# A change to a kernel

A Trainium2 kernel in raw Bass. Each change is traced through the code before it is run; then its result is given, and at the end why.

## The inputs

From the reference program:

~~~python
D_MODEL = 1024
BATCH = 1
SEQ = 512
DEPTH = 1
D_MIX = D_MODEL
D_A = D_MIX // 2
D_B = D_MIX - D_A
HEAD_A = 64
G_A = D_A // HEAD_A
HEAD_B = 64
H_B = D_B // HEAD_B
CHUNK = 128
DECAY_RANK = 64
ICLR_RANK = 64
LN_EPS = 1e-5
GN_EPS = 64e-5
ALPHA = (2 * DEPTH) ** 0.25
BETA = (8 * DEPTH) ** -0.25
N_COLS_A = 3 * D_A
N_COLS_B = 4 * D_B + DECAY_RANK + ICLR_RANK
N_COLS = N_COLS_A + N_COLS_B
DEPTH_2 = 2
CTX_LEN = 256
GRID_W = 64
N_MIXERS = 3
E_BRANCH = 2 * D_MODEL
MLA_HEADS = D_MODEL // 64
MLA_NOPE = 128
MLA_ROPE = 64
MLA_V = 128
MLA_WIDTH = MLA_HEADS * MLA_V
MLA_Q_RANK = D_MODEL // 4
MLA_KV_RANK = D_MODEL // 8
MLA_SPLITS = (MLA_Q_RANK, MLA_Q_RANK + MLA_KV_RANK, MLA_Q_RANK + MLA_KV_RANK + MLA_ROPE)
MLA_IN = MLA_Q_RANK + MLA_KV_RANK + MLA_ROPE + MLA_WIDTH
ROPE_BASE = 10000.0
Q_BLOCK = 128
S5_GROUP = 16
S5_GROUPS = E_BRANCH // S5_GROUP
S5_STATE = 64
S5_CHUNK = 128
DT_MIN = 0.001
DT_MAX = 0.1
CONV_WIDTH = 31
CONV_PAD = CONV_WIDTH // 2
def setup_inputs(seed=0):
    out = dict(first_inputs(seed))
    for name, value in second_inputs(seed + 1).items():
        if name != "x":
            out[name + "_2"] = value
    return out
def setup_inputs(seed=0):
    import zlib
    import numpy as np
    out = dict(_drawn_inputs(seed))
    spreads = {}
    factors = {'b_ada': 3.985,
     'ln_v_g': 8.0,
     'ln_v_b': 8.0,
     'b_spatial': 3.405,
     'w_up': 3.04,
     'k_k': 5.125,
     'k_a': 3.3,
     'gn_g': 7.695,
     'gn_b': 8.0,
     'ln_b': 2.761,
     'c_2': 2.767,
     'ctx_2': 8.0,
     'c_ctx_2': 8.0,
     'b_mod_2': 8.0,
     'mla_w_in_2': 2.946,
     'mla_q_norm_2': 8.0,
     'mla_kv_norm_2': 8.0,
     'mla_w_uq_2': 8.0,
     'mla_w_uk_2': 8.0,
     'mla_w_uv_2': 3.115,
     'mla_w_out_2': 3.155,
     's5_w_in_2': 4.412,
     's5_lam_re_2': 64.0,
     's5_lam_im_2': 64.0,
     's5_log_dt_2': 64.0,
     's5_b_re_2': 64.0,
     's5_b_im_2': 64.0,
     's5_c_re_2': 64.0,
     's5_c_im_2': 64.0,
     's5_d_2': 4.871,
     's5_w_glu_2': 4.421,
     's5_b_glu_2': 51.104,
     's5_w_out_2': 4.358}
    for name, (base, spread) in spreads.items():
        noise = np.random.default_rng([zlib.crc32(name.encode()), seed]).standard_normal(out[name].shape)
        drawn = base * np.exp(spread * noise) if base else spread * noise
        out[name] = __import__('jax').numpy.asarray(drawn.astype(out[name].dtype))
    for name, factor in factors.items():
        out[name] = (out[name] * factor).astype(out[name].dtype)
    return out
~~~

## The kernel

This version passes the check below. Parts that the changes do not touch are left out, as marked.

~~~python
import math
from contextlib import ExitStack
import numpy as np
import concourse.bass as bass
from concourse import mybir
ALU = mybir.AluOpType
ACT = mybir.ActivationFunctionType
AX = mybir.AxisListType
F32 = mybir.dt.float32
F32R = mybir.dt.float32r
P = 128
BANK = 512
D = 1024
KD = D // P
T = 512
CTX = 256
# ... lines 17 to 20 left out
HEAD = 64
NPAIR = D_B // P
CHUNK = 64
NCHUNK = T // CHUNK
W_IN_TILES = 29
IN_ORDER = [*range(4, 8), *range(0, 4), *range(8, W_IN_TILES)]
LEVELS = 5
# ... lines 28 to 34 left out
SOFTMAX_SCALE = (128 + 64) ** -0.5
GROUPS, STATE, GS = 128, 64, 16
PAIRS = GROUPS // 2
STEP = 8
C_LAT, C_CTX = T // STEP, CTX // STEP
C_ALL = C_CTX + C_LAT
SLOT = KD * P
RING = 6
# ... lines 43 to 49 stand in the diff
    ("c_2", KD), ("c_ctx_2", KD), ("b_mod_0", 3 * KD), ("b_mod_1", 3 * KD), ("ln_g_20", KD),
    ("ln_b_20", KD), ("ln_g_21", KD), ("ln_b_21", KD), ("q_norm", 2), ("kv_norm", 1),
# ... lines 52 to 57 left out
def constants():
    r = np.arange(P)
    row, col = r[:, None], r[None, :]
# ... lines 61 to 77 left out
    out["reset"] = np.tile((np.arange(T) % CHUNK != 0).astype(np.float32), (P, 1))
    pos = np.arange(T, dtype=np.float32)
    inv = (np.float32(10000.0) ** (-np.arange(16, dtype=np.float32) / np.float32(16))).astype(np.float32)
    ang_r = np.floor(pos / 64)[:, None] * inv
    ang_c = (pos % 64)[:, None] * inv
# ... lines 83 to 96 stand in the diff
    s += [("mla_in", i, SLOT, ("mla_in", i)) for i in range(4)]
    s += [("mla_in", i, SLOT, ("mla_in", i)) for i in range(4, 20)]
    s += [("mla_head", i, 768, ("head", i)) for i in range(HEADS)]
    s += [("mla_out", i, SLOT, ("mla_out", i)) for i in range(2 * KD)]
# ... lines 101 to 104 left out
class Count:
    def __init__(self, semaphore, table):
        self.semaphore, self.table, self.value = semaphore, table, 0
    def mark(self, *step):
        self.table[step] = (self.semaphore, self.value)
    def up(self, *step):
        self.value += 1
        if step:
            self.mark(*step)
        return self.value
def build(nc, io, known):
    stream = weight_stream()
    slot_of = {key: n for n, (_, _, _, key) in enumerate(stream)}
    memory = ExitStack()
    with memory:
        psum = memory.enter_context(nc.psum_tensor("psum", [P, 8, BANK], F32))
        pe_done = memory.enter_context(nc.semaphore("pe_done"))
        act_done = memory.enter_context(nc.semaphore("act_done"))
        dve_done = memory.enter_context(nc.semaphore("dve_done"))
        pool_done = memory.enter_context(nc.semaphore("pool_done"))
        done = {"pe": pe_done, "act": act_done, "dve": dve_done, "pool": pool_done}
        steps = {}
        pe_count, act_count = Count("pe", steps), Count("act", steps)
        dve_count, pool_count = Count("dve", steps), Count("pool", steps)
        def at(*step):
            who, count = known.get(step, ("pe", 1))
            return done[who], count
        small_loaded = memory.enter_context(nc.semaphore("small_loaded"))
        x_loaded = memory.enter_context(nc.semaphore("x_loaded"))
# ... lines 134 to 136 left out
        slot_loaded = [memory.enter_context(nc.semaphore(f"slot_loaded_{i}")) for i in range(RING)]
        s5_loaded = [memory.enter_context(nc.semaphore(f"s5_loaded_{i}")) for i in range(4)]
        lam_loaded = memory.enter_context(nc.semaphore("lam_loaded"))
        table_loaded = memory.enter_context(nc.semaphore("table_loaded"))
        lags_moved = [memory.enter_context(nc.semaphore(f"lags_moved_{i}")) for i in range(4)]
        def sb(stack, name, shape):
            return stack.enter_context(nc.sbuf_tensor(name, [P] + shape, F32))
        ring = sb(memory, "ring", [RING, SLOT])
        const = sb(memory, "const", [CONST_ROOM])
# ... lines 146 to 156 stand in the diff
                return const[:, n:n + CHUNK]
            n = MASKS.index(name)
# ... lines 159 to 164 stand in the diff
        def slot(key):
            return ring[:, slot_of[key] % RING, :]
        def tile_w(key, k, width=P):
            return slot(key)[:, k * width:(k + 1) * width]
        def need_slot(e, key):
            n = slot_of[key]
            e.wait_ge(slot_loaded[n % RING], 16 * (n // RING + 1))
        def bank(n, a=0, b=BANK):
            return psum[:, n, a:b]
        def flat(a, b):
            return psum[:, :, :].rearrange("p b n -> p (b n)")[:, a:b]
        def over(ap, n):
# ... lines 177 to 208 stand in the diff
                parts = [(flat(5 * BANK - CTX, 5 * BANK), 0, CTX), (flat(5 * BANK, 5 * BANK + T), CTX, T)]
            sums = flat(5 * BANK + T - tokens, 5 * BANK + T)
# ... lines 211 to 215 left out
                            ins = nc.tensor.matmul(o, mask("ones"), src[:, k, a:a + n],
                                                   start=(k == 0), stop=(k == KD - 1))
# ... lines 218 to 255 left out
        def split_weights(name, buffers, keys):
# ... lines 257 to 279 left out
            def pe_part(pe, u, out, values, first, last):
                pe.wait_ge(*at(name, "rest", u))
                for k in range(UNIT_K):
                    ks = slice(k * P, (k + 1) * P)
# ... lines 284 to 300 left out
        def start_dve(dve):
            for i, v in enumerate((LN_EPS, GN_EPS, NORM_EPS, 1e-12)):
                nc.vector.memset(eps[:, i:i + 1], v).then_inc(dve_done, 1)
# ... lines 304 to 351 stand in the diff
        uT = sb(gm, "uT", [4, T])
        gT = sb(gm, "gT", [4, T])
# ... lines 354 to 397 left out
        def project_dve(dve):
# ... lines 399 to 402 left out
            for i in range(17):
# ... lines 404 to 407 left out
                dst = rkvg[:, i, :] if i < 16 else wdad[:, :]
# ... lines 409 to 512 left out
        up = sb(rw, "up", [D_B])
# ... lines 514 to 537 left out
        def half(e):
            return slice(64 * e, 64 * e + 64)
# ... lines 540 to 545 left out
        def rwkv_start_dve(dve):
            nc.vector.tensor_scalar(kscale[:, 0, :], col("k_a"), -1.0, 1.0, ALU.mult, ALU.add).then_inc(dve_done, 1)
# ... lines 548 to 551 left out
        def rwkv_prep_pe(pe, q):
            if q == 0:
                pe.wait_ge(*at("tanh_wd"))
# ... lines 555 to 580 stand in the diff
                ins.then_inc(pe_done, 1)
                pe_count.up("rw", q, "turned", tt)
        def rwkv_prep_act(act, q):
# ... lines 584 to 586 left out
            nc.scalar.activation(a_cm[:, :], bank(0), ACT.Sigmoid, bias=col("w0", q)).then_inc(act_done, 1)
# ... lines 588 to 608 left out
        def rwkv_prep_dve(dve, q):
# ... lines 610 to 624 left out
            dve.wait_ge(dve_done, dve_count.up("rw", q, "G"))
            v.tensor_scalar(k_new[:, :], k_, col("k_k", q), None, ALU.mult).then_inc(dve_done, 1)
# ... lines 627 to 632 stand in the diff
            v.tensor_tensor(kk[:, :], k_new[:, :], tmp[:, :], ALU.mult).then_inc(dve_done, 1)
            dve.wait_ge(dve_done, dve_count.up())
            dve.wait_ge(*at("rw", q, "rate"))
            v.tensor_scalar(k_new[:, :], b_rate[:, :], col("k_a", q), kscale[:, 0, q:q + 1], ALU.mult, ALU.add).then_inc(dve_done, 1)
# ... lines 637 to 654 left out
            v.tensor_tensor(ke_cm[:, :], k_new[:, :], ke_cm[:, :], ALU.mult).then_inc(dve_done, 1)
# ... lines 656 to 662 stand in the diff
        def rwkv_unit_pe(pe, q):
# ... lines 664 to 692 left out
            for level in range(1, LEVELS + 1):
                last = level == LEVELS
# ... lines 695 to 713 left out
            for e in range(2):
                b = 4 * e + 1
                ZT, AKV = unit["ZT", e], unit["AKV", e]
                pe.wait_ge(*at("rw", q, "AKV_copied", e))
                pe.wait_ge(*at("rw", q, ("ZT", LEVELS), e))
                for tt in range(TT):
                    for part in range(2):
                        for odd in range(2):
                            h = half(odd)
                            src = tm[h, tt, 0, half(e)] if part == 0 else AKV[h, tt, :]
# ... lines 724 to 727 left out
            for e in range(2):
# ... lines 729 to 747 left out
                for tt in range(TT):
                    for odd in range(2):
                        rows = half(odd)
                        o = psum[half(e), 4 * odd, tt * HEAD:(tt + 1) * HEAD]
                        mm(o, W[rows, tt, 0:HEAD], tm[rows, tt, 1, half(e)], start=True, stop=True)
                    for part in range(2):
                        for odd in range(2):
                            rows = half(odd)
                            o = psum[half(e), 4 * odd, 256 + tt * HEAD:256 + (tt + 1) * HEAD]
                            lhs, rhs = ((tm[rows, tt, 1, half(e)], W[rows, tt, HEAD:P]),
                                        (tm[rows, tt, 2, half(e)], tm[rows, tt, 3, half(e)]))[part]
                            ins = mm(o, lhs, rhs, start=(part == 0), stop=(part == 1))
# ... lines 760 to 766 stand in the diff
                pe.wait_ge(*at("rw", q, "state_added", c))
                for e in range(2):
                    ins = mm(psum[half(e), 3 + 4 * odd, tt * CHUNK:(tt + 1) * CHUNK], states[half(e), c, :], r_read[half(e), cs],
# ... lines 770 to 773 left out
                if c < NCHUNK - 1:
                    for e in range(2):
                        ins = mm(psum[half(e), 5, c * HEAD:(c + 1) * HEAD], carry[half(e), c, :], states[half(e), c, :],
# ... lines 777 to 784 stand in the diff
                nc.scalar.activation(unit["AT", e][:, :, :], blocks(4 * e + 1), ACT.Copy).then_inc(act_done, 1)
                act.wait_ge(act_done, act_count.up("rw", q, "AT_copied", e))
            for level in range(1, LEVELS + 1):
                for e in range(2):
                    act.wait_ge(*at("rw", q, ("U", level), e))
                    nc.scalar.activation(unit["U", e][:, :, :], blocks(4 * e + 1), ACT.Copy).then_inc(act_done, 1)
                    act.wait_ge(act_done, act_count.up("rw", q, ("U_copied", level), e))
            for e in range(2):
                act.wait_ge(*at("rw", q, "AKV", e))
                nc.scalar.activation(unit["AKV", e][:, :, :], tt4(bank(4 * e, 0, 256)), ACT.Copy).then_inc(act_done, 1)
                act.wait_ge(act_done, act_count.up("rw", q, "AKV_copied", e))
            for e in range(2):
# ... lines 797 to 802 stand in the diff
                act.wait_ge(act_done, act_count.up("rw", q, "y_copied"))
# ... lines 804 to 814 left out
        def rwkv_unit_dve(dve, q):
# ... lines 816 to 863 left out
            for odd in range(2):
                v.tensor_tensor(carry[:, odd:NCHUNK:2, :], blocks(4 * odd), decay_eye[:, odd:NCHUNK:2, :],
                                ALU.add).then_inc(dve_done, 1)
                dve.wait_ge(dve_done, dve_count.up("rw", q, "carry"))
            for odd in range(2):
                v.tensor_copy(inject[:, odd:NCHUNK:2, :], tt4(bank(4 * odd, 256, 512))).then_inc(dve_done, 1)
# ... lines 870 to 872 left out
            for c in range(1, NCHUNK - 1):
                dve.wait_ge(*at("rw", q, "state_mm", c))
# ... lines 875 to 881 stand in the diff
                nc.tensor.matmul(bank(2 * (q % 2)), mask("block_ones"), rkvg[:, q, :], start=True, stop=True).then_inc(pe_done, 1)
                pe_count.up("gn", q, "sum")
                pe.wait_ge(*at("gn", q, "sq"))
                nc.tensor.matmul(bank(2 * (q % 2) + 1), mask("block_ones"), tmp[:, :], start=True, stop=True).then_inc(pe_done, 1)
                pe_count.up("gn", q, "ss")
        def group_norm_act(act):
            for q in range(NPAIR):
                act.wait_ge(*at("gn", q, "ss"))
                nc.scalar.activation(kk[:, :], bank(2 * (q % 2) + 1), ACT.Sqrt, bias=eps[:, 1:2], scale=1.0 / HEAD).then_inc(act_done, 1)
# ... lines 891 to 964 left out
        NPD = 2 * PAIRS
        power = sb(layers, "power", [2, NPD, STEP + 1])
        b_factor = sb(layers, "b_factor", [2, NPD])
        decay8 = sb(layers, "decay8", [NPD])
# ... lines 969 to 1016 left out
                        ins = nc.tensor.matmul(o, mask("ones"), sq3[:, 0, a:a + n], start=True, stop=True)
# ... lines 1018 to 1024 left out
                            ins = nc.tensor.matmul(o, mask("ones"), (sq3[:, 1, a:a + n], h2q[:, a:a + n])[i],
                                                   start=(i == 0), stop=(i == 1))
# ... lines 1027 to 1061 left out
            def tt(o, a, b, op):
                v.tensor_tensor(o, a, b, op).then_inc(dve_done, 1)
                dve.wait_ge(dve_done, dve_count.up())
# ... lines 1065 to 1442 left out
        s5 = ExitStack()
        TILE_PAIRS = PAIRS // KE
        TPD = 2 * TILE_PAIRS
        bc = sb(s5, "bc", [4, TPD, GS])
        b_bar = sb(s5, "b_bar", [2, 2, TPD, GS])
        b_bar_split = sb(s5, "b_bar_split", [2, TPD, 2, GS])
        c_pow = sb(s5, "c_pow", [2, 2, TPD, STEP + 1, GS])
# ... lines 1450 to 1457 stand in the diff
        skip = sb(s5, "skip", [PAIRS])
        eye = sb(s5, "eye", [GS])
        u_tm = ctxT[:, :, :].rearrange("p k t -> p (k t)").rearrange("p (b g s i) -> p b g s i", b=2, s=STEP, i=GS)
        b_bar = const[:, CONST_ROOM - 2 * TPD * GS:CONST_ROOM].rearrange("p (r t i) -> p r t i", r=2, i=GS)
        lags = const[:, 4 * P:4 * P + 2 * 4 * 240].rearrange("p (b g n) -> p b g n", b=2, n=240)
        mod_c, mod_s, zs = (dve_tmp[:, i * 4 * C_ALL:(i + 1) * 4 * C_ALL].rearrange("p (d r c) -> p d r c", d=2, r=2)
                            for i in range(3))
        def s5_start_dve(dve):
            v = nc.vector
            for k in range(KD):
                v.tensor_scalar(h3[:, k, :, 0:C_CTX], ctxT[:, k, :].rearrange("p (c s) -> p s c", s=STEP),
                                mods[1][:, KD + k, 0:1], mods[1][:, k, 0:1], ALU.mult, ALU.add).then_inc(dve_done, 1)
                dve.wait_ge(dve_done, dve_count.up())
# ... lines 1471 to 1476 stand in the diff
            dve.wait_ge(dve_done, dve_count.up())
        def tile_cols(m):
            return slice(m * TPD, (m + 1) * TPD)
        def b_bar_pool(pool, m):
            def tt(o, a, b, op, *key):
                nc.gpsimd.tensor_tensor(o, a, b, op).then_inc(pool_done, 1)
                pool.wait_ge(pool_done, pool_count.up(*key))
# ... lines 1484 to 1494 left out
        def b_pow_pool(pool, m):
            def tt(o, a, b, op, *key):
                nc.gpsimd.tensor_tensor(o, a, b, op).then_inc(pool_done, 1)
                pool.wait_ge(pool_done, pool_count.up(*key))
# ... lines 1499 to 1501 left out
            part = pool_tmp[:, :].rearrange("p (t s i) -> p t s i", t=TILE_PAIRS, s=STEP)
# ... lines 1503 to 1513 left out
        def c_pow_dve(dve, m, i):
# ... lines 1515 to 1522 left out
            part = dve_tmp[:, :].rearrange("p (t s i) -> p t s i", t=TPD, s=n)
# ... lines 1524 to 1580 left out
        def u_act(act, m, hf):
# ... lines 1582 to 1586 left out
            src = psum[0:C_ALL, hf, :].rearrange("p (s g i) -> p g s i", s=4, i=GS)
# ... lines 1588 to 1590 left out
        def b_split_act(act, m):
# ... lines 1592 to 1596 left out
            for e in range(2):
                nc.scalar.activation(b_bar_split[:, :, :, e, :], b_bar, ACT.Copy,
                                     scale=mask("block_ones")[:, 64 * e:64 * e + 1]).then_inc(act_done, 1)
# ... lines 1600 to 1617 left out
        def lags_dve(dve, m):
            if m >= KE:
                return
            rows = slice(0, 2 * GS)
            for hf in range(2):
# ... lines 1623 to 1625 left out
                src = psum[rows, 4, :].rearrange("p (g n) -> p g n", g=2)[:, :, 0:240]
# ... lines 1627 to 1637 left out
        def turn_pe(pe, n):
            m, pair = divmod(n, TILE_PAIRS)
# ... lines 1640 to 1656 left out
            for e in range(2):
                src = u_tm[0:C_ALL, m % 2, 2 * pair + e, :, :].rearrange("p s i -> p (s i)")
# ... lines 1659 to 1661 left out
        def turn_act(act, n):
            if n >= PAIRS:
                return
            act.wait_ge(*at("s5", "b_turned", n))
# ... lines 1666 to 1682 stand in the diff
            pe.wait_ge(*at("s5", "u_t", n))
            if n >= 1:
                pe.wait_ge(*at("s5", "x_read", n - 1))
            for d in range(2):
                for ri in range(2):
# ... lines 1688 to 1694 stand in the diff
            v = nc.vector
            m, pair = divmod(n, TILE_PAIRS)
            def tt(o, a, b, op, *key):
                v.tensor_tensor(o, a, b, op).then_inc(dve_done, 1)
                dve.wait_ge(dve_done, dve_count.up(*key))
            x = bank(6, 0, 4 * C_ALL).rearrange("p (d r c) -> p d r c", d=2, r=2)
# ... lines 1701 to 1725 stand in the diff
            if n >= 1:
                pe.wait_ge(*at("s5", "y_tm", n - 1))
# ... lines 1728 to 1739 stand in the diff
        def y_act(act, n):
            m, pair = divmod(n, TILE_PAIRS)
# ... lines 1742 to 1744 left out
            for e in range(2):
                g = 2 * pair + e
                nc.scalar.activation(y_tm[0:C_LAT, :, g * GS:(g + 1) * GS],
                                     psum[0:C_LAT, 5 + 2 * e, 0:P].rearrange("p (t i) -> p t i", i=GS), ACT.Copy).then_inc(act_done, 1)
# ... lines 1749 to 1783 left out
        def s5_act(act):
            u_act(act, 0, 0)
# ... lines 1786 to 1795 stand in the diff
                        u_act(act, m + 1, 0)
                    if pair == 2:
# ... lines 1798 to 1942 left out
        def output_sync(sp):
            for k in range(KD):
                sp.wait_ge(*at("ln3", "out", k))
                sp.dma_start(io["out"][:, k, :], z3[:, k, :]).then_inc(stored, 16)
            sp.wait_ge(stored, 16 * KD)
# ... lines 1948 to 1963 stand in the diff
                        sp.dma_start(up[64 * e2:64 * e2 + 64, :], io["up"][64 * e2:64 * e2 + 64, :]).then_inc(gmlp_loaded, 16)
                if n == slot_of[("mla_in", 4)]:
                    sp.wait_ge(*at("end", "first_block", "dve"))
                    sp.wait_ge(*at("end", "first_block", "pe"))
                    sp.wait_ge(*at("end", "first_block", "act"))
                    sp.dma_start(ctxT[:, :, :], io["ctxT"]).then_inc(ctx_loaded, 16)
                    sp.dma_start(lam, io["lam"]).then_inc(lam_loaded, 16)
# ... lines 1971 to 1978 left out
                        sp.wait_ge(*at("s5", "b_bar", tile))
                        sp.wait_ge(*at("s5", "c_pow", tile))
                        sp.dma_start(bc[:, :, :, :], io["bc"][tile + 1]).then_inc(table_loaded, 16)
                    sp.wait_ge(*at("s5", "lag", tile))
# ... lines 1983 to 1987 left out
                        sp.wait_ge(*at("s5", "y", TILE_PAIRS * (tile - 1) - 1))
# ... lines 1989 to 2051 left out
        def _(dve):
# ... lines 2053 to 2080 left out
            glu_dve(dve)
            s5_out_dve(dve)
# ... lines 2083 to 2088 stand in the diff
            for q in range(NPAIR):
                rwkv_unit_pool(pool, q)
            phase_end(pool, pool_count, "rwkv")
# ... lines 2092 to 2109 left out
    return np.concatenate([w, b, a, d, c], axis=-1)
# ... lines 2111 to 2127 left out
    o["w_ada"] = tiles(i["w_ada"], KD)
# ... lines 2129 to 2156 left out
OUT_SHAPE = (P, KD, T)
def program(nc, shapes, known):
    io = {name: nc.dram_tensor(f"in_{name}", shape, F32, kind="ExternalInput").ap() for name, shape in shapes.items()}
    io["lags"] = nc.dram_tensor("lags", (2, GS, 8, 240), F32, kind="Internal").ap()
    io["out"] = nc.dram_tensor("outT", OUT_SHAPE, F32, kind="ExternalOutput").ap()
# ... lines 2162 to 2173 left out
~~~

## The check

Each version is built for the chip and then run in the instruction-level simulator with its race detector on. The run must end, and the outputs must be finite and agree with the reference within bounds. A version can fail by a data race, a semaphore race, a deadlock, NaN or inf, wrong values, a read of memory that it has not written, or a refusal by the build. The simulator fills memory that was never written with NaN and refuses most reads of bytes that still belong to an earlier tile. The race detector takes semaphore waits and drains, with what follows from them, as order. Queue order serves between TensorE's matmuls and transposes, except in the row-tile case below; on another engine it does not order a compute instruction's write after an earlier compute instruction's read, whatever the distance. It also counts as data races, when nothing orders them, two engines on one PSUM bank and 32-partition quadrant, reads included; two matmuls from different row tiles of one tiling mode into one bank and quadrant; and two Pool instructions in which different Q7 cores both read or both write the same 16 partitions, the cores being counted from each operand's start partition. A wait on an engine's compute instruction covers its earlier compute instructions. Most reads of SBUF or PSUM bytes last written under another tensor's name are refused, padding included.

## Change 1, to the kernel above

~~~diff
--- before.py
+++ after.py
@@ -43,7 +43,7 @@
 MASKS = ["ident", "ones", "block_ones", "dup"]
 CHUNK_MASKS = ["diag2_lower", "diag2_upper", "incl_upper", "strict_upper",
                "level1", "level2", "level3", "level4", "level5"]
-TABLES = {"reset": T, "rope": T}
+TABLES = {"reset": T, "rope": T, "pick": 8}
 COLUMNS = [
     ("c", KD), ("b_ada", 3 * KD), ("mu_b", 17), ("w0", NPAIR), ("a0", NPAIR), ("k_k", NPAIR),
     ("k_a", NPAIR), ("r_k", NPAIR), ("gn_g", NPAIR), ("gn_b", NPAIR), ("ln_g", KD), ("ln_b", KD),
@@ -83,14 +83,21 @@
     ang = np.concatenate([ang_r, ang_r, ang_c, ang_c], axis=-1).astype(np.float32)
     sign = np.repeat(np.array([-1, 1, -1, 1], np.float32), 16)
     out["rope"] = np.concatenate([np.cos(ang).T, (np.sin(ang) * sign).T]).astype(np.float32)
+    out["pick"] = ((row // 32 == np.arange(8)[None, :] // 2) & (row % 32 == np.arange(8)[None, :] % 2)).astype(np.float32)
     return np.ascontiguousarray(np.concatenate([out[k] for k in MASKS + CHUNK_MASKS + list(TABLES)], axis=1))
 N_MASKS = len(MASKS) * P + len(CHUNK_MASKS) * CHUNK
 N_CONST = N_MASKS + sum(TABLES.values())
 N_LAGS, N_B_BAR = 2 * 8 * 240 // 2, 2 * 8 * GS
 CONST_ROOM = max(N_CONST, len(MASKS) * P + N_LAGS + N_B_BAR)
+FOUR = 4
+VECTOR_BATCHES = [[("ada", i) for i in (2 * n, 2 * n + 1, KD + 2 * n, KD + 2 * n + 1)] for n in range(4)]
+VECTOR_BATCHES += [[("ada", 2 * KD + FOUR * n + j) for j in range(FOUR)] for n in range(2)]
+VECTOR_BATCHES += [[(f"mod{layer}", FOUR * n + j) for j in range(FOUR)] for layer in range(2) for n in range(6)]
+FIRST_GATE, FIRST_MOD = 4, 6
 def weight_stream():
-    s = [("w_ada", i, SLOT, ("ada", i)) for i in range(3 * KD)]
+    s = [("w_ada", i, SLOT, key) for batch in VECTOR_BATCHES[:4] for key in batch for i in (key[1],)]
     s += [("w_in", i, SLOT, ("in", i)) for i in IN_ORDER]
+    s += [("w_ada", i, SLOT, ("ada", i)) for i in range(2 * KD, 3 * KD)]
     s += [("w_mod_0", i, SLOT, ("mod0", i)) for i in range(3 * KD)]
     s += [("w_mod_1", i, SLOT, ("mod1", i)) for i in range(3 * KD)]
     s += [("w_out", i, SLOT, ("out", i)) for i in range(KD)]
@@ -146,11 +153,9 @@
         cols = sb(memory, "cols", [N_COLUMNS])
         xT = sb(memory, "xT", [KD, T])
         eps = sb(memory, "eps", [4])
-        misc = sb(memory, "misc", [18 * KD])
+        misc = sb(memory, "misc", [15 * KD])
         ada = misc[:, 0:3 * KD]
         mods = [misc[:, (3 + 6 * i) * KD:(9 + 6 * i) * KD].rearrange("p (i v) -> p i v", v=2) for i in range(2)]
-        vec2 = misc[:, 15 * KD:17 * KD].rearrange("p (i v) -> p i v", v=2)
-        silu_c = misc[:, 17 * KD:18 * KD].unsqueeze(2)
         def mask(name):
             if name in CHUNK_MASKS:
                 n = len(MASKS) * P + CHUNK_MASKS.index(name) * CHUNK
@@ -159,6 +164,7 @@
             return const[:, n * P:(n + 1) * P]
         reset = const[:, N_MASKS:N_MASKS + T]
         rope = const[:, N_MASKS + T:N_MASKS + 2 * T]
+        pick = const[:, N_MASKS + 2 * T:N_MASKS + 2 * T + 8]
         def col(name, i=None):
             a, n = COLUMN_AT[name]
             return cols[:, a:a + n] if i is None else cols[:, a + i:a + i + 1]
@@ -177,32 +183,38 @@
             return ap.unsqueeze(1).broadcast_to([P, n, ap.shape[-1]])
         def along(ap, n):
             return ap.unsqueeze(2).broadcast_to([P, ap.shape[-1], n])
-        MOD_BATCH = 2 * 3 * KD // (2 * NPAIR)
-        def mod_batch(n):
-            layer, first_tile = divmod(n * MOD_BATCH, 3 * KD)
-            return layer, range(first_tile, first_tile + MOD_BATCH)
-        def mod2_pe(pe, n, bank_no, a, b):
-            layer, batch = mod_batch(n)
-            for j in range(a, b):
-                key = (f"mod{layer}", batch[j])
-                need_slot(pe, key)
-                for k in range(KD):
-                    ins = nc.tensor.matmul(bank(bank_no, 2 * j, 2 * j + 2), tile_w(key, k), vec2[:, k, :],
+        first = ExitStack()
+        vectors = sb(first, "vectors", [2, KD, 32])
+        vec_row = sb(first, "vec_row", [4, P])
+        def rows_pe(pe, n, out, ks=range(KD)):
+            batch = VECTOR_BATCHES[n]
+            if ks[0] == 0:
+                for key in batch:
+                    need_slot(pe, key)
+            for k in ks:
+                for j, key in enumerate(batch):
+                    ins = nc.tensor.matmul(out[32 * j:32 * j + 32, :], vectors[:, min(n // FIRST_MOD, 1), k, :], tile_w(key, k),
                                            start=(k == 0), stop=(k == KD - 1))
+            if ks[-1] == KD - 1:
                 ins.then_inc(pe_done, 1)
-                pe_count.up("free", slot_of[key])
-                pe_count.mark("mod2", n, "turned")
-        def mod2_dve(dve, n, bank_no):
-            layer, batch = mod_batch(n)
-            a, b = batch[0], batch[-1] + 1
-            dve.wait_ge(*at("mod2", n, "turned"))
-            nc.vector.tensor_tensor(mods[layer][:, a:b, :], bank(bank_no, 0, 2 * MOD_BATCH).rearrange("p (i v) -> p i v", v=2),
-                                    along(col(f"b_mod_{layer}")[:, a:b], 2), ALU.add).then_inc(dve_done, 1)
-            dve.wait_ge(dve_done, dve_count.up("mod2", n, "added"))
-            if b == 3 * KD:
-                nc.vector.tensor_scalar(mods[layer][:, KD:2 * KD, :], mods[layer][:, KD:2 * KD, :], 1.0, None,
-                                        ALU.add).then_inc(dve_done, 1)
-                dve.wait_ge(dve_done, dve_count.up("mod2", n, "added"))
+                pe_count.up("vec", n, "rows")
+                for key in batch:
+                    pe_count.mark("free", slot_of[key])
+        def turn_rows_pe(pe, n, row, out):
+            pe.wait_ge(*at("vec", n, "copied"))
+            nc.tensor.matmul(out, vec_row[:, row, :], pick, start=True, stop=True).then_inc(pe_done, 1)
+            pe_count.up("vec", n, "turned")
+        def add_rows_dve(dve, n, src):
+            layer, part = divmod(n - FIRST_MOD, 6)
+            a = FOUR * part
+            dst, bias = mods[layer][:, a:a + FOUR, :], along(col(f"b_mod_{layer}")[:, a:a + FOUR], 2)
+            dve.wait_ge(*at("vec", n, "turned"))
+            src = src.rearrange("p (i v) -> p i v", v=2)
+            if part in (2, 3):
+                nc.vector.scalar_tensor_tensor(out=dst, in0=src, scalar=1.0, in1=bias, op0=ALU.add, op1=ALU.add).then_inc(dve_done, 1)
+            else:
+                nc.vector.tensor_tensor(dst, src, bias, ALU.add).then_inc(dve_done, 1)
+            dve.wait_ge(dve_done, dve_count.up("vec", n, "added"))
         def layer_norm_cm(name, z, tokens, sq, stat, gain, shift, eps_col, outs):
             parts = [(flat(5 * BANK, 5 * BANK + T), 0, T)]
             if tokens > T:
@@ -304,48 +316,51 @@
                 dve.wait_ge(dve_done, dve_count.up())
             dve.wait_ge(small_loaded, 32)
             dve_count.mark("eps")
-        first = ExitStack()
         hT = sb(first, "hT", [KD, T])
-        ada_row = hT[:, 0:6, :].rearrange("p k t -> p (k t)")
+        def vectors_pool(pool):
+            nc.gpsimd.memset(vectors[:, :, :, :], 0.0).then_inc(pool_done, 1)
+            pool_count.up("vectors_zero")
         def ada_act(act):
-            act.wait_ge(small_loaded, 32)
-            nc.scalar.activation(silu_c[:, :, 0], col("c"), ACT.Silu).then_inc(act_done, 1)
-            act.wait_ge(act_done, act_count.up())
-            for i, name in enumerate(("c_ctx_2", "c_2")):
-                nc.scalar.activation(vec2[:, :, i], col(name), ACT.Silu).then_inc(act_done, 1)
-                act.wait_ge(act_done, act_count.up("vectors"))
+            act.wait_ge(small_loaded, 16)
+            act.wait_ge(*at("vectors_zero"))
+            for dst, name in ((vectors[:, 0, :, 0], "c"), (vectors[:, 1, :, 0], "c_ctx_2"), (vectors[:, 1, :, 1], "c_2")):
+                nc.scalar.activation(dst, col(name), ACT.Silu).then_inc(act_done, 1)
+                act_count.up("vectors", name)
         def ada_pe(pe):
-            pe.wait_ge(*at("vectors"))
-            for i in range(3 * KD):
-                need_slot(pe, ("ada", i))
-                for k in range(KD):
-                    ins = nc.tensor.matmul(psum[0:1, i // 4, (i % 4) * P:(i % 4 + 1) * P], silu_c[:, k, :],
-                                           tile_w(("ada", i), k), start=(k == 0), stop=(k == KD - 1))
-                ins.then_inc(pe_done, 1)
-                pe_count.up("free", slot_of[("ada", i)])
-                pe_count.mark("ada", "sum", i)
-            for n in range(6):
-                pe.wait_ge(*at("ada", "row", n))
-                for i in range(4 * n, 4 * n + 4):
-                    ins = nc.tensor.matmul(bank(7, i, i + 1), ada_row[0:1, i * P:(i + 1) * P], mask("ones")[0:1, 0:1],
-                                           start=True, stop=True)
-            ins.then_inc(pe_done, 1)
-            pe_count.up("ada", "turned")
+            pe.wait_ge(*at("vectors", "c"))
+            pe.wait_ge(small_loaded, 32)
+            for n in range(4):
+                rows_pe(pe, n, bank(n, 0, P))
+                turn_rows_pe(pe, n, n, bank(4 + n, 0, 8))
         def ada_dve(dve):
-            for n in range(6):
-                dve.wait_ge(*at("ada", "sum", 4 * n + 3))
-                nc.vector.tensor_copy(ada_row[0:1, n * BANK:(n + 1) * BANK], psum[0:1, n, :]).then_inc(dve_done, 1)
-                dve.wait_ge(dve_done, dve_count.up("ada", "row", n))
-            dve.wait_ge(*at("ada", "turned"))
-            nc.vector.tensor_tensor(ada, bank(7, 0, 3 * KD), col("b_ada"), ALU.add).then_inc(dve_done, 1)
-            dve.wait_ge(dve_done, dve_count.up())
-            nc.vector.tensor_scalar(ada[:, KD:2 * KD], ada[:, KD:2 * KD], 1.0, None, ALU.add).then_inc(dve_done, 1)
-            dve.wait_ge(dve_done, dve_count.up())
-            dve.wait_ge(x_loaded, 16)
-            for k in range(KD):
-                nc.vector.tensor_scalar(hT[:, k, :], xT[:, k, :], ada[:, KD + k:KD + k + 1],
-                                        ada[:, k:k + 1], ALU.mult, ALU.add).then_inc(dve_done, 1)
-                dve.wait_ge(dve_done, dve_count.up("hT", k))
+            for n in range(4):
+                dve.wait_ge(*at("vec", n, "rows"))
+                nc.vector.tensor_copy(vec_row[:, n, :], bank(n, 0, P)).then_inc(dve_done, 1)
+                dve_count.up("vec", n, "copied")
+                shift, scale = (slice(i * KD + 2 * n, i * KD + 2 * n + 2) for i in range(2))
+                dve.wait_ge(*at("vec", n, "turned"))
+                nc.vector.tensor_tensor(ada[:, shift], bank(4 + n, 0, 4)[:, 0:4:2], col("b_ada")[:, shift],
+                                        ALU.add).then_inc(dve_done, 1)
+                dve_count.up()
+                nc.vector.scalar_tensor_tensor(out=ada[:, scale], in0=bank(4 + n, 4, 8)[:, 0:4:2], scalar=1.0,
+                                               in1=col("b_ada")[:, scale], op0=ALU.add, op1=ALU.add).then_inc(dve_done, 1)
+                dve.wait_ge(dve_done, dve_count.up())
+                dve.wait_ge(x_loaded, 16)
+                for k in (2 * n, 2 * n + 1):
+                    nc.vector.tensor_scalar(hT[:, k, :], xT[:, k, :], ada[:, KD + k:KD + k + 1],
+                                            ada[:, k:k + 1], ALU.mult, ALU.add).then_inc(dve_done, 1)
+                    dve_count.up("hT", k)
+        def gate_dve(dve):
+            for n in range(2):
+                dve.wait_ge(*at("vec", FIRST_GATE + n, "turned"))
+                gate = slice(2 * KD + FOUR * n, 2 * KD + FOUR * n + FOUR)
+                nc.vector.tensor_tensor(ada[:, gate], turned_rows(n)[:, 0:8:2], col("b_ada")[:, gate], ALU.add).then_inc(dve_done, 1)
+                dve.wait_ge(dve_done, dve_count.up("vec", FIRST_GATE + n, "added"))
+        def turned_rows(i):
+            return bank(7, 3 * P + 8 * i, 3 * P + 8 * i + 8)
+        def prep_batches(q):
+            first_mod = FIRST_MOD + 3 * q
+            return (FIRST_GATE, FIRST_GATE + 1, first_mod) if q == 0 else (first_mod,)
         rkvg = sb(first, "rkvg", [16, T])
         wdad = sb(first, "wdad", [T])
         gm = ExitStack()
@@ -555,26 +570,28 @@
                 pe.wait_ge(gmlp_loaded, 16 * 6)
             cs = slice(q * P, (q + 1) * P)
             if q > 0:
-                pe.wait_ge(*at("mod2", 2 * q - 1, "added"))
+                pe.wait_ge(*at("vec", FIRST_MOD + 3 * q - 1, "added"))
                 pe.wait_ge(*at("rw", q - 1, "y_copied"))
                 pe.wait_ge(*at("rw", q - 1, "state_added", NCHUNK - 1))
             nc.tensor.matmul(bank(0), up[0:64, cs], wdad[0:64, :], start=True, stop=True).then_inc(pe_done, 1)
             pe_count.up("rw", q, "w_raw")
             nc.tensor.matmul(bank(1), up[64:128, cs], wdad[64:128, :], start=True, stop=True).then_inc(pe_done, 1)
             pe_count.up("rw", q, "a_raw")
-            mod2_pe(pe, 2 * q, 7, 0, 1)
+            for i, n in enumerate(prep_batches(q)):
+                rows_pe(pe, n, bank(7, i * P, (i + 1) * P))
             pe.wait_ge(*at("rw", q, "k_sq"))
             nc.tensor.matmul(bank(2), mask("block_ones"), tmp[:, :], start=True, stop=True).then_inc(pe_done, 1)
             pe_count.up("rw", q, "k_ss")
-            mod2_pe(pe, 2 * q, 7, 1, MOD_BATCH - 1)
+            for i, n in enumerate(prep_batches(q)):
+                turn_rows_pe(pe, n, i, turned_rows(i))
             pe.wait_ge(*at("rw", q, "rk"))
             nc.tensor.matmul(bank(3), mask("block_ones"), tmp[:, :], start=True, stop=True).then_inc(pe_done, 1)
             pe_count.up("rw", q, "rk_sum")
-            mod2_pe(pe, 2 * q, 7, MOD_BATCH - 1, MOD_BATCH)
             pe.wait_ge(*at("rw", q, "operands"))
             for tt in range(TT):
                 if tt == TT - 1:
-                    pe.wait_ge(*at("mod2", 2 * q, "added"))
+                    for n in prep_batches(q):
+                        pe.wait_ge(*at("vec", n, "added"))
                 ts = slice(tt * P, (tt + 1) * P)
                 for n, src in enumerate((a_cm[:, ts], be_cm[:, ts], ke_cm[:, ts], rkvg[:, 8 + q, ts])):
                     ins = nc.tensor.transpose(bank(4 + tt, n * P, (n + 1) * P), src, mask("ident"))
@@ -627,6 +644,12 @@
             dve.wait_ge(dve_done, dve_count.up())
             v.tensor_tensor(tmp[:, :], k_new[:, :], k_new[:, :], ALU.mult).then_inc(dve_done, 1)
             dve.wait_ge(dve_done, dve_count.up("rw", q, "k_sq"))
+            batches = prep_batches(q)
+            dve.wait_ge(*at("vec", batches[-1], "rows"))
+            v.tensor_copy(vec_row[:, 0:len(batches), :], bank(7, 0, len(batches) * P).rearrange("p (i c) -> p i c", c=P)).then_inc(dve_done, 1)
+            dve_count.up()
+            for n in batches:
+                dve_count.mark("vec", n, "copied")
             dve.wait_ge(*at("rw", q, "k_norm"))
             v.reciprocal(tmp[:, :], kk[:, :]).then_inc(dve_done, 1)
             dve.wait_ge(dve_done, dve_count.up())
@@ -656,7 +679,9 @@
             dve.wait_ge(dve_done, dve_count.up())
             v.tensor_tensor(r_, r_, g_cm[:, :], ALU.mult).then_inc(dve_done, 1)
             dve.wait_ge(dve_done, dve_count.up("rw", q, "operands"))
-            mod2_dve(dve, 2 * q, 7)
+            if q == 0:
+                gate_dve(dve)
+            add_rows_dve(dve, FIRST_MOD + 3 * q, turned_rows(len(prep_batches(q)) - 1))
             dve.wait_ge(*at("rw", q, "rk_sum"))
             v.tensor_tensor(k_, bank(3), v_, ALU.mult).then_inc(dve_done, 1)
             dve.wait_ge(dve_done, dve_count.up("rw", q, "bonus"))
@@ -760,7 +785,8 @@
                 ins.then_inc(pe_done, 1)
                 pe_count.up("rw", q, "chunks", e)
             pe_count.mark("rw", q, "unit_mm")
-            mod2_pe(pe, 2 * q + 1, 1, 0, 1)
+            loop_batches = (FIRST_MOD + 3 * q + 1, FIRST_MOD + 3 * q + 2)
+            rows_pe(pe, loop_batches[0], bank(1, 0, P))
             for c in range(1, NCHUNK):
                 tt, odd = divmod(c, 2)
                 cs = slice(c * CHUNK, (c + 1) * CHUNK)
@@ -777,8 +803,10 @@
                                  start=True, stop=True)
                     ins.then_inc(pe_done, 1)
                     pe_count.up("rw", q, "state_mm", c)
-                if c < MOD_BATCH:
-                    mod2_pe(pe, 2 * q + 1, 1, c, c + 1)
+                if c <= 4:
+                    rows_pe(pe, loop_batches[1], bank(6, 0, P), range(2 * c - 2, 2 * c))
+                if c >= 5 and c < NCHUNK - 1:
+                    turn_rows_pe(pe, loop_batches[c - 5], 3 if c == 5 else 0, bank(1 if c == 5 else 6, P, P + 8))
         def rwkv_unit_act(act, q):
             for e in range(2):
                 act.wait_ge(*at("rw", q, "AT"))
@@ -797,6 +825,11 @@
                 act.wait_ge(*at("rw", q, "W", e))
                 nc.scalar.activation(unit["W", e][:, :, :], tt4(bank(4 * e + 1)), ACT.Copy).then_inc(act_done, 1)
                 act.wait_ge(act_done, act_count.up("rw", q, "W_copied", e))
+            for i in range(2):
+                n = FIRST_MOD + 3 * q + 1 + i
+                act.wait_ge(*at("vec", n, "rows"))
+                nc.scalar.activation(vec_row[:, (3, 0)[i], :], bank((1, 6)[i], 0, P), ACT.Copy).then_inc(act_done, 1)
+                act_count.up("vec", n, "copied")
             act.wait_ge(*at("rw", q, "y"))
             for odd in range(2):
                 nc.scalar.activation(by_parity(rkvg[:, q, :], odd), blocks(3 + 4 * odd), ACT.Copy).then_inc(act_done, 1)
@@ -875,7 +908,8 @@
                 v.tensor_tensor(states[:, c + 1, :], bank(5, c * HEAD, (c + 1) * HEAD), inject[:, c, :],
                                 ALU.add).then_inc(dve_done, 1)
                 dve.wait_ge(dve_done, dve_count.up("rw", q, "state_added", c + 1))
-            mod2_dve(dve, 2 * q + 1, 1)
+            for i in range(2):
+                add_rows_dve(dve, FIRST_MOD + 3 * q + 1 + i, bank((1, 6)[i], P, P + 8))
         def group_norm_pe(pe):
             for q in range(NPAIR):
                 pe.wait_ge(*at("rw", q, "y_copied"))
@@ -1450,8 +1484,9 @@
         b_pow = sb(s5, "b_pow", [2, 2, TPD, STEP, GS])
         pool_tmp = sb(s5, "pool_tmp", [512])
         table = sb(s5, "table", [2, 2, TPD, C_ALL])
+        decay = sb(s5, "decay", [4, C_ALL])
         b_pow_t = sb(s5, "b_pow_t", [2, 4, P])
-        u_t = sb(s5, "u_t", [2, 2, 2, C_ALL])
+        u_t = sb(s5, "u_t", [2, 2, C_CTX + C_ALL])
         x_in = sb(s5, "x_in", [2, 2, 2, C_LAT])
         lag_m = sb(s5, "lag_m", [2, 2 * TILE_PAIRS, P])
         y_tm = sb(s5, "y_tm", [STEP, P])
@@ -1471,6 +1506,8 @@
                 v.tensor_scalar(h3[:, k, :, C_CTX:C_ALL], xT[:, k, :].rearrange("p (c s) -> p s c", s=STEP),
                                 mods[1][:, KD + k, 1:2], mods[1][:, k, 1:2], ALU.mult, ALU.add).then_inc(dve_done, 1)
                 dve.wait_ge(dve_done, dve_count.up("h3", k))
+            v.memset(decay[:, :, 0:1], 0.0).then_inc(dve_done, 1)
+            dve.wait_ge(dve_done, dve_count.up())
             dve.wait_ge(small_loaded, 48)
             v.tensor_tensor(eye[0:2 * GS, :], mask("ident")[0:2 * GS, 0:GS], mask("ident")[0:2 * GS, GS:2 * GS],
                             ALU.add).then_inc(dve_done, 1)
@@ -1666,17 +1703,27 @@
             if n >= 2:
                 act.wait_ge(*at("s5", "x", n - 2))
             nc.scalar.activation(b_pow_t[:, n % 2, :, :], bank(2).rearrange("p (j c) -> p j c", j=4), ACT.Copy).then_inc(act_done, 1)
-            act.wait_ge(act_done, act_count.up("s5", "b_pow_t", n))
+            act_count.up("s5", "b_pow_t", n)
             act.wait_ge(*at("s5", "u_turned", n))
             if n >= 2:
                 act.wait_ge(*at("s5", "y", n - 2))
             src = bank(3, 0, 2 * C_ALL).rearrange("p (e c) -> p e c", e=2)
-            nc.scalar.activation(u_t[:, n % 2, 0, :, :], src, ACT.Copy).then_inc(act_done, 1)
-            act.wait_ge(act_done, act_count.up())
-            nc.scalar.activation(u_t[:, n % 2, 1, :, 0:C_CTX], src[:, :, C_CTX - 1::-1], ACT.Copy).then_inc(act_done, 1)
-            act.wait_ge(act_done, act_count.up())
-            nc.scalar.activation(u_t[:, n % 2, 1, :, C_CTX:C_ALL], src[:, :, C_ALL - 1:C_CTX - 1:-1], ACT.Copy).then_inc(act_done, 1)
-            act.wait_ge(act_done, act_count.up("s5", "u_t", n))
+            nc.scalar.activation(u_t[:, n % 2, :, 0:C_ALL], src, ACT.Copy).then_inc(act_done, 1)
+            act_count.up()
+            nc.scalar.activation(u_t[:, n % 2, :, C_ALL:C_ALL + C_CTX], src[:, :, 0:C_CTX], ACT.Copy).then_inc(act_done, 1)
+            act_count.up("s5", "u_t", n)
+        def decay_act(act, n):
+            if n >= PAIRS:
+                return
+            if n >= 1:
+                act.wait_ge(*at("s5", "scanned", n - 1))
+            for d in range(2):
+                nc.scalar.activation(decay[:, 2 * d:2 * d + 2, 1:C_ALL], over(mask("ones")[:, 1:C_ALL], 2), ACT.Copy,
+                                     scale=decay8[:, 2 * n + d:2 * n + d + 1]).then_inc(act_done, 1)
+                act_count.up("s5", "decay", n)
+        def u_seq(n, d, e):
+            last = C_CTX + C_ALL - 1
+            return u_t[:, n % 2, e, 0:C_ALL] if d == 0 else u_t[:, n % 2, e, last:last - C_ALL:-1]
         def x_pe(pe, n):
             if n >= PAIRS:
                 return
@@ -1688,7 +1735,7 @@
                     j = 2 * d + ri
                     for e in range(2):
                         ins = nc.tensor.matmul(psum[half(e), 6, j * C_ALL:(j + 1) * C_ALL],
-                                               b_pow_t[:, n % 2, j, half(e)], u_t[:, n % 2, d, e, :], start=True, stop=True)
+                                               b_pow_t[:, n % 2, j, half(e)], u_seq(n, d, e), start=True, stop=True)
             ins.then_inc(pe_done, 1)
             pe_count.up("s5", "x", n)
         def state_dve(dve, n):
@@ -1701,25 +1748,30 @@
             both_parts = lambda i, a, b: (table[:, m % 2, i, 2 * pair:2 * pair + 2, a:b].unsqueeze(2)
                                           .broadcast_to([P, 2, 2, b - a]))
             dve.wait_ge(*at("s5", "x", n))
-            tt(mod_c, x, both_parts(0, 0, C_ALL), ALU.mult)
+            v.tensor_tensor(mod_c, x, both_parts(0, 0, C_ALL), ALU.mult).then_inc(dve_done, 1)
+            dve_count.up()
             tt(mod_s, x, both_parts(1, 0, C_ALL), ALU.mult, "s5", "x_read", n)
-            tt(mod_c[:, :, 0, :], mod_c[:, :, 0, :], mod_s[:, :, 1, :], ALU.add)
+            v.tensor_tensor(mod_c[:, :, 0, :], mod_c[:, :, 0, :], mod_s[:, :, 1, :], ALU.add).then_inc(dve_done, 1)
+            dve_count.up()
             tt(mod_c[:, :, 1, :], mod_c[:, :, 1, :], mod_s[:, :, 0, :], ALU.subtract)
-            for d in range(2):
-                decay = decay8[:, 2 * n + d:2 * n + d + 1].broadcast_to([P, C_ALL])
-                for ri in range(2):
-                    v.tensor_tensor_scan(zs[:, d, ri, :], decay, mod_c[:, d, ri, :], 0.0, ALU.mult, ALU.add).then_inc(dve_done, 1)
-                    dve.wait_ge(dve_done, dve_count.up())
+            dve.wait_ge(*at("s5", "decay", n))
+            flat3 = lambda ap: ap.rearrange("p d r c -> p (d r c)")
+            v.tensor_tensor_scan(flat3(zs), decay[:, :, :].rearrange("p j c -> p (j c)"), flat3(mod_c), 0.0,
+                                 ALU.mult, ALU.add).then_inc(dve_done, 1)
+            dve.wait_ge(dve_done, dve_count.up("s5", "scanned", n))
             a, b = C_CTX - 1, C_ALL - 1
-            tt(mod_c[:, :, :, 0:C_LAT], zs[:, :, :, a:b], both_parts(0, a, b), ALU.mult)
+            v.tensor_tensor(mod_c[:, :, :, 0:C_LAT], zs[:, :, :, a:b], both_parts(0, a, b), ALU.mult).then_inc(dve_done, 1)
+            dve_count.up()
             tt(mod_s[:, :, :, 0:C_LAT], zs[:, :, :, a:b], both_parts(1, a, b), ALU.mult)
             if n >= 2:
                 dve.wait_ge(*at("s5", "y", n - 2))
             for d in range(2):
                 for ri, op in enumerate((ALU.subtract, ALU.add)):
                     o = x_in[:, n % 2, d, ri, :]
-                    o = o if d == 0 else o[:, ::-1]
-                    tt(o, mod_c[:, d, ri, 0:C_LAT], mod_s[:, d, 1 - ri, 0:C_LAT], op, "s5", "x_in", n)
+                    v.tensor_tensor(o if d == 0 else o[:, ::-1], mod_c[:, d, ri, 0:C_LAT], mod_s[:, d, 1 - ri, 0:C_LAT],
+                                    op).then_inc(dve_done, 1)
+                    dve_count.up("s5", "x_in", n)
+            dve.wait_ge(*at("s5", "x_in", n))
         def y_pe(pe, n):
             m, pair = divmod(n, TILE_PAIRS)
             pe.wait_ge(*at("s5", "x_in", n))
@@ -1728,12 +1780,13 @@
             if pair == 0:
                 pe.wait_ge(lags_moved[2 + m % 2], 16 * 8 * (m // 2 + 1))
             cp = c_pow[:, m % 2, :, :, :, :]
+            out = [psum[0:C_LAT, 5 + 2 * e, 0:P] for e in range(2)]
             for e in range(2):
-                o = psum[0:C_LAT, 5 + 2 * e, 0:P]
-                nc.tensor.matmul(o, u_t[:, n % 2, 0, e, C_CTX:C_ALL], lag_m[:, m % 2, 2 * pair + e, :], start=True, stop=False)
-                for d, lo in ((0, 1), (1, 0)):
-                    for ri in range(2):
-                        ins = nc.tensor.matmul(o, x_in[half(e), n % 2, d, ri, :], cp[half(e), ri, 2 * pair + d, lo:lo + STEP, :],
+                nc.tensor.matmul(out[e], u_t[:, n % 2, e, C_CTX:C_ALL], lag_m[:, m % 2, 2 * pair + e, :], start=True, stop=False)
+            for d, lo in ((0, 1), (1, 0)):
+                for ri in range(2):
+                    for e in range(2):
+                        ins = nc.tensor.matmul(out[e], x_in[half(e), n % 2, d, ri, :], cp[half(e), ri, 2 * pair + d, lo:lo + STEP, :],
                                                start=False, stop=(d == 1 and ri == 1))
             ins.then_inc(pe_done, 1)
             pe_count.up("s5", "y", n)
@@ -1786,10 +1839,12 @@
             u_act(act, 0, 1)
             b_split_act(act, 0)
             turn_act(act, 0)
+            decay_act(act, 0)
             for m in range(KE):
                 for pair in range(TILE_PAIRS):
                     n = m * TILE_PAIRS + pair
                     turn_act(act, n + 1)
+                    decay_act(act, n + 1)
                     if pair == 0 and m > 0:
                         y_turn_act(act, m - 1)
                     if pair == 1:
@@ -1948,16 +2003,18 @@
         block = memory.enter_context(nc.Block())
         @block.sync
         def _(sp):
-            sp.dma_start(const[:, 0:N_CONST], io["const"]).then_inc(small_loaded, 16)
             sp.dma_start(cols[:, :], io["cols"]).then_inc(small_loaded, 16)
-            sp.dma_start(xT[:, :, :], io["xT"]).then_inc(x_loaded, 16)
             for n, (tensor, i, floats, _) in enumerate(stream):
+                if n == FOUR:
+                    sp.wait_ge(small_loaded, 16)
+                    sp.dma_start(const[:, 0:N_CONST], io["const"]).then_inc(small_loaded, 16)
+                    sp.dma_start(xT[:, :, :], io["xT"]).then_inc(x_loaded, 16)
                 if n == 8:
                     sp.dma_start(lnv[:, :, :], io["lnv"].partition_broadcast(P)).then_inc(gmlp_loaded, 16)
                     sp.dma_start(w_sp[:, :, :], io["w_sp"]).then_inc(gmlp_loaded, 16)
                     for e2 in range(2):
                         sp.dma_start(b_sp[64 * e2:64 * e2 + 64, :, :], io["b_sp"][e2].partition_broadcast(64)).then_inc(gmlp_loaded, 16)
-                if n == slot_of[("mod0", RING - 1)]:
+                if n == slot_of[("ada", 2 * KD + RING - 1)]:
                     for who in ("pe", "act", "dve"):
                         sp.wait_ge(*at("end", "projections", who))
                     for e2 in range(2):
@@ -2083,6 +2140,7 @@
             ln3_dve(dve)
         @block.gpsimd
         def _(pool):
+            vectors_pool(pool)
             project_pool(pool)
             mask_pool(pool)
             phase_end(pool, pool_count, "projections")
~~~

### Trace

Step 1. Inventory, in diff order.
- TABLES gains "pick" (8 columns); `constants` builds it.
- VECTOR_BATCHES has 4+2+12 = 18 batches. The stream becomes 16 ada tiles, 29 w_in, 8 ada, then mod0, mod1.
- misc shrinks by 3·KD floats; `vec2` and `silu_c` go.
- `rows_pe`, `turn_rows_pe` and `add_rows_dve` replace `mod2_*`; `vectors` and `vec_row` are new SBUF tensors in `first`.
- `ada_*` is rewritten over banks 0-3 (rows) and 4-7 (turned). `gate_dve`, `turned_rows` and `prep_batches` are new.
- rwkv prep puts rows in bank 7 columns 0-383 and turned values from column 384.
- The rwkv loop uses banks 1 and 6, with ACT copies into `vec_row` rows 3 and 0.
- s5: `decay` [4, C_ALL] is new, `u_t` is reshaped, one scan replaces four, several waits go, and `y_pe` interleaves its matmuls.
- SP order changes, and Pool zeroes `vectors`.

Step 2. Stream and slots. Consumption is batches 0-3 (n = 0..15), w_in (16..44), batches 4, 5, 6 (45..56), then 7, 8 and onward. That is stream order. A batch needs four slots and RING is 6. `("ada", 21)` has n = 50, where slot 44, the last w_in, is reused. PE ends its projections without n ≥ 45, so SP's wait there can be met. The gmlp_loaded count is 1+1+2+2 = 6, matching `16 * 6`. SP waits for 16 on small_loaded before the const DMA starts, so 16 can only mean cols.

Step 3. Values. `rows_pe` writes vector v of tile j to partition 32j+v, with zeros in the other rows. `pick` selects row 32j+v for column 2j+v, so turned column 2j+v is tile j, vector v. For ada, `[:, 0:4:2]` takes tiles 0 and 1 (shift), and columns 4-8 take tiles 2 and 3 (scale). `part in (2, 3)` covers tiles 8..15, exactly KD..2·KD. `min(n // 6, 1)` picks vector set 0 for n < 6. The values hold.

Step 4. Are the four column tiles legal in one bank? They start at partitions 0, 32, 64 and 96, and the Trainium skill's PSUM page makes the zero region bank × quadrant, so each start flag clears only its own quadrant. All four use the full row range, so no two row tiles meet. Later groups in bank 7 start after the earlier ones have ended.

Step 5. New SBUF bytes. Pool zeroes `vectors`, ACT waits for `vectors_zero`, and PE waits for `("vectors", "c")`. Set 1 is read only in rwkv, after further ACT waits. `vec_row` row 0: the ACT write at loop q waits for PE rows issued after PE's prep turn. The next DVE write waits for PE rows of the next batch, which follow the turn that waited for ACT's copy. Every reuse is ordered.

Step 6. ada phase. The PE turn of n waits for "copied" n, and DVE reads bank 4+n after "turned" n. Each n has its own two banks, so PE's next rows meet no reader. Before projecting, PE has waited for copied 3, which covers DVE's reads of banks 0-6. Bank 7 is covered only from hT 6; which bank the first projection tile uses is left out.

Step 7. Prep at q = 0. `prep_batches(0)` is (4, 5, 6). PE issues rows for all three in bank 7, columns 0-127, 128-255 and 256-383. DVE waits for `at("vec", batches[-1], "rows")`, that is 6, before copying 384 columns of bank 7. PE has no further write to bank 7 until a turn, and the turn waits for "copied". The copy is safe.

Step 8. The turns. PE runs `for i, n in enumerate(prep_batches(q)): turn_rows_pe(pe, n, i, turned_rows(i))`:
- n = 4 writes bank 7 columns 384-391;
- n = 5 writes 392-399;
- n = 6 writes 400-407.

Each increments pe_done by one, at say counts t, t+1 and t+2. All three wait for the same "copied" mark, so nothing separates them on the consumer's side.

DVE later runs `gate_dve`. Its first trip waits for `at("vec", FIRST_GATE + n, "turned")` with n = 0, so pe_done ≥ t, and reads `turned_rows(0)` in bank 7. Is turn 5, at t+1, finished by then? The wait does not say so. It writes the same bank over all four quadrants. Its columns differ, but the PSUM page makes a collision a matter of bank × quadrant, not address.

Step 9. Can another wait order them? PE's printed work after k_ss is the three turns, then `pe.wait_ge(*at("rw", q, "rk"))` and rk_sum. For DVE to know that turn 6 is done, it must have waited for turn 5 or 6 or for rk_sum, directly or through ACT. DVE waits for `rk_sum` only after `gate_dve` and `add_rows_dve`. `k_norm` follows k_ss, which is issued before the turns. PE's transposes, the next thing ACT could pass on, come after PE's own "operands" wait, and their last group waits for "added". Lines 637-654 are left out, but the only later PE product before the transposes is rk_sum, whose wait is printed afterwards. So no edge appears from turn 5 or 6 to the first gate read. The reverse order is not made either, since turn 5 waits only for "copied". The second trip (wait t+1) is likewise unordered with turn 6. The q = 1..3 preps have one batch and do not show this.

Step 10. The rwkv loop. Rows of batch 7 go to bank 1; batch 8 goes to bank 6 over c = 1..4 with k = 0-1 up to 6-7. Turns come at c = 5 (bank 1) and c = 6 (bank 6), each after ACT's copy. Each bank has one turn, so DVE's reads there meet no later PE write until the next prep, which waits for batch 6+3q-1 "added".

Step 11. s5. With C_CTX 32 and C_ALL 96, `u_seq` for d = 1 runs from 127 down to 32: the context copy reversed, then the latents reversed, as before. The flattened scan has decay 0 at column 0 of each of four segments, so state resets. The columns come from the DVE memset and ACT's 1..95, with "decay" and "scanned" handshakes. The dropped DVE waits leave disjoint pairs, covered by the next wait. `y_pe` keeps rows half(0) in bank 5 and half(1) in bank 7. Whether DVE waits for a later ACT step ahead of a scan is in left-out lines, as is the producer of `decay8`.

Step 12. Weighing. The arithmetic, the slots and the SBUF reuse hold. The fault met first is at q = 0: DVE's gate reads of bank 7 against PE's turns of batches 5 and 6 in that bank, with no wait between them. The detector goes by semaphore order, so spacing in time does not excuse it. The possible s5 hang rests on unseen lines and would come later. The forecast is a data race on PSUM bank 7.

Verdict before the run: it fails with a data race (chance of passing: 13 in 100).

### Result

The version failed with a data race.

~~~text
PsumBankConflict: PSUM bank conflict (core 0): DVE READ(psum) and the earlier PE WRITE(psum) both use PSUM bank 7, partitions 0-31, and nothing orders them: the earlier instruction is PE instruction #994 and engine DVE is only synchronized with PE instructions through #992.
Prior Instruction I-2135 :  PE Matmult wait:S[dve_done]>=97 out=[dt.float32@psum_set+3984:[[4096, 128], [1, 8]]] in=[dt.float32@const_set+2112:[[2688, 128], [1, 8]], dt.float32@vec_row_set+256:[[512, 128], [1, 128]]] start_tensor_calc=True stop_tensor_calc=True tile_size=(128, 128) tile_position=(0, 0)  update:S[pe_done]++1
Current Instruction I-18215 : DVE TensorTensor wait:S[pe_done]>=73 out=[dt.float32@misc_set+16:[[120, 128], [1, 4]]] in=[dt.float32@psum_set+3968:[[4096, 128], [2, 4]], dt.float32@cols_set+24:[[240, 128], [1, 4]]] op=AluOpType.add  update:S[dve_done]++1
~~~

## Trying a fix

Steps 8 and 9 found it: #992 to #994 are the turns of batches 4, 5 and 6. The matmul at 3984 writes bank 7 column 400; the gate read at 3968 waits only for `pe_done` 73, batch 4's turn. The repair must wait for batch 6's turn.

~~~diff
--- before.py
+++ after.py
@@ -353,5 +353,5 @@
         def gate_dve(dve):
             for n in range(2):
-                dve.wait_ge(*at("vec", FIRST_GATE + n, "turned"))
+                dve.wait_ge(*at("vec", FIRST_MOD, "turned"))
                 gate = slice(2 * KD + FOUR * n, 2 * KD + FOUR * n + FOUR)
                 nc.vector.tensor_tensor(ada[:, gate], turned_rows(n)[:, 0:8:2], col("b_ada")[:, gate], ALU.add).then_inc(dve_done, 1)
~~~

Both gate reads now follow the last of the three turns, and the next printed PE write to bank 7, the last transpose group, waits for all three "added" marks. No cycle arises: the turns need only the "copied" mark, which DVE reaches before `gate_dve`. The remaining risk is a fault hidden behind this one, chiefly a hang in s5, where ACT's `decay_act(act, n + 1)` waits for "scanned" n and part of the order is left out. That risk is moderate. Chance of passing: 83 in 100.

The patched version passed the check.

The run confirms that a wait for batch 6's turn removes the reported conflict and that no later fault fails the check; the patched version was not run on a chip. The patch cures the fault. It gives up only the overlap of the gate reads with the later turns, which was the fault itself. The wait on the second trip repeats the first and adds no order. No other printed place needs mending.

## Why change 1 failed

The check counts two engines on one PSUM bank and 32-partition quadrant as a conflict when nothing orders them, whatever the columns, and the Trainium skill's PSUM page agrees. Before the change, `pe_count.mark("mod2", n, "turned")` was moved on at each tile, so DVE's wait covered the batch's last write in bank 7. On a chip an overlap would raise `PSUM_COLLISION` and can spoil the read, per that page. Much DVE work precedes the read, so overlap is likely rare; not run.

The trace in hindsight. The forecast was right, by the right cause. Steps 8 and 9 decided it, and their conclusion holds. One clause of step 9 is false: a wait for turn 5 would not tell DVE that turn 6 is done; a wait for turn 6 or for a later PE matmul does, directly or through ACT.

Step 9 passed over left-out lines 637-654, and the message's "only synchronized with PE instructions through #992" settles that gap. Step 6 left the first projection bank open, step 5 leaned on unnamed "further ACT waits", and step 11 left a possible s5 hang and the producer of `decay8` to unseen lines. The patched version differs from the failing one only in the gate wait, so in the simulator none of these fails.

To carry over. When several small matmul results are packed into one PSUM bank with a separate count each, check every read on another engine against every write to the same bank and quadrant, not just against the one that fills its own columns. Either the read waits for the write, or the write waits for the read.
